# A change to a kernel

A Trainium2 kernel in raw Bass. Each change is traced through the code before it is run; then its result is given, and at the end why.

## The inputs

From the reference program:

~~~python
D_MODEL = 1024
BATCH = 1
SEQ = 2048
DEPTH = 2
CHUNK = 64
D_MIX = D_MODEL
N_GROUPS = 4
GROUP_W = D_MIX // N_GROUPS
HEAD_DIM = 64
N_HEADS_G = GROUP_W // HEAD_DIM
FOX_BLOCK = 128
SWA_WINDOW = 128
SWA_CHUNKS = SWA_WINDOW // CHUNK
SWA_KV_HEADS = 2
KV_W = SWA_KV_HEADS * HEAD_DIM
RWKV_LORA = 64
RWKV_PRE = 3 * GROUP_W + 2 * RWKV_LORA
CONV_WIDTH = 3
ROPE_THETA = 10000.0
EPS = 1e-6
RWKV_LN_EPS = 64e-5
IN_COLS = (GROUP_W, GROUP_W, GROUP_W, N_HEADS_G, GROUP_W,
           RWKV_PRE, GROUP_W,
           GROUP_W, KV_W, KV_W, GROUP_W,
           GROUP_W, GROUP_W, GROUP_W, GROUP_W)
D_IN = 3 * GROUP_W + N_HEADS_G + GROUP_W + RWKV_PRE + GROUP_W + GROUP_W + 2 * KV_W + GROUP_W + 4 * GROUP_W
kernel_name = "hybrid_fox_rwkv7_swa_shortconv_trunk"
_drawn_inputs = setup_inputs
def setup_inputs(seed: int = 0) -> dict:
    key = jax.random.key(seed)
    ks = jax.random.split(key, 24)
    f32 = jnp.float32
    L = DEPTH
    def nrm(k, shape, scale):
        return jax.random.normal(k, shape, f32) * scale
    return {
        "x": nrm(ks[0], (BATCH, SEQ, D_MODEL), 1.0),
        "norm_g": 1.0 + nrm(ks[1], (L, D_MODEL), 0.02),
        "w_in": nrm(ks[2], (L, D_MODEL, D_IN), D_MODEL ** -0.5),
        "fox_b_f": 2.0 + nrm(ks[3], (L, N_HEADS_G), 0.5),
        "fox_q_norm": 1.0 + nrm(ks[4], (L, HEAD_DIM), 0.02),
        "fox_k_norm": 1.0 + nrm(ks[5], (L, HEAD_DIM), 0.02),
        "rwkv_mu": jax.random.uniform(ks[6], (L, RWKV_PRE), f32),
        "rwkv_w0": -3.0 + nrm(ks[7], (L, GROUP_W), 0.5),
        "rwkv_w_up": nrm(ks[8], (L, RWKV_LORA, GROUP_W), 0.1 * RWKV_LORA ** -0.5),
        "rwkv_a0": nrm(ks[9], (L, GROUP_W), 0.1),
        "rwkv_a_up": nrm(ks[10], (L, RWKV_LORA, GROUP_W), 0.5 * RWKV_LORA ** -0.5),
        "rwkv_k_k": 0.85 + nrm(ks[11], (L, GROUP_W), 0.05),
        "rwkv_k_a": 1.0 + nrm(ks[12], (L, GROUP_W), 0.05),
        "rwkv_r_k": nrm(ks[13], (L, N_HEADS_G, HEAD_DIM), 0.1),
        "rwkv_ln_g": 1.0 + nrm(ks[14], (L, GROUP_W), 0.02),
        "rwkv_ln_b": nrm(ks[15], (L, GROUP_W), 0.02),
        "swa_sinks": nrm(ks[16], (L, N_HEADS_G), 0.5),
        "swa_q_norm": 1.0 + nrm(ks[17], (L, HEAD_DIM), 0.02),
        "swa_k_norm": 1.0 + nrm(ks[18], (L, HEAD_DIM), 0.02),
        "conv_w": nrm(ks[19], (L, CONV_WIDTH, GROUP_W), CONV_WIDTH ** -0.5),
        "w_out": nrm(ks[20], (L, D_MIX, D_MODEL), D_MIX ** -0.5),
    }
def setup_inputs(seed=0):
    import zlib
    import numpy as np
    out = dict(_drawn_inputs(seed))
    spreads = {}
    factors = {'fox_q_norm': 8.0,
     'fox_k_norm': 8.0,
     'rwkv_w_up': 8.0,
     'rwkv_a0': 3.029,
     'rwkv_k_k': 4.39,
     'rwkv_ln_g': 7.222,
     'rwkv_ln_b': 6.724,
     'swa_sinks': 8.0,
     'swa_q_norm': 8.0,
     'swa_k_norm': 8.0}
    for name, (base, spread) in spreads.items():
        noise = np.random.default_rng([zlib.crc32(name.encode()), seed]).standard_normal(out[name].shape)
        drawn = base * np.exp(spread * noise) if base else spread * noise
        out[name] = __import__('jax').numpy.asarray(drawn.astype(out[name].dtype))
    for name, factor in factors.items():
        out[name] = (out[name] * factor).astype(out[name].dtype)
    return out
~~~

## The kernel

This version passes the check below. Parts that the changes do not touch are left out, as marked.

~~~python
import concourse.bass as bass
from concourse import mybir
from contextlib import ExitStack
import numpy as np
F32 = mybir.dt.float32
F32R = mybir.dt.float32r
BF16 = mybir.dt.bfloat16
ALU = mybir.AluOpType
ACT = mybir.ActivationFunctionType
AX = mybir.AxisListType
L, T, DM = 2, 2048, 1024
GW, HD, NH = 256, 64, 4
DIN = 3972
KC = DM // 128
TB = 512
NB = T // TB
NT = T // 128
PAD = 64
CH = 64
R_FQ, R_FK, R_FV, R_FF, R_FG = 0, 256, 512, 768, 772
# ... lines 21 to 37 left out
    def sb(self, n, shape, dt=F32):
        return self.ctx.enter_context(self.nc.sbuf_tensor(f"{self.name}_{n}", shape, dt))
    def ps(self, n, shape, dt=F32):
        return self.ctx.enter_context(self.nc.psum_tensor(f"{self.name}_{n}", shape, dt))
    def sem(self, n):
        self.sems.append(self.nc.alloc_semaphore(f"{self.name}_{n}"))
        return self.sems[-1]
# ... lines 45 to 47 left out
def phase_transpose(nc, consts, source, target, projT=None):
    with ExitStack() as ctx:
        to_channels = projT is not None
        P = Phase(nc, ctx, "lx" if to_channels else "sx")
        two = range(2)
        ident = P.sb("ident", [128, 128])
# ... lines 54 to 56 left out
        c_in, z_rdy, z_st = (P.sem(n) for n in ("c_in", "z_rdy", "z_st"))
        x_in, x_free, t_done, t_free, o_rdy, st = ([P.sem(f"{n}{q}") for q in two] for n in ("x_in", "x_free", "t_done", "t_free", "o_rdy", "st"))
        block = ctx.enter_context(nc.Block())
# ... lines 60 to 70 left out
            def store(t, q):
                sp.wait_ge(o_rdy[q], 1)
                sp.sem_inc(o_rdy[q], -1)
                sp.dma_start(tile(target, t, to_channels), xo[q][:]).then_inc(st[q], 16)
# ... lines 75 to 90 left out
        def _(pe):
            pe.wait_ge(c_in, 16)
            with pe.Fori(0, NT // 2) as i:
                for q in two:
                    pe.wait_ge(x_in[q], 16)
                    pe.sem_inc(x_in[q], -16)
                    pe.wait_ge(t_free[q], 1)
                    pe.sem_inc(t_free[q], -1)
                    for k in range(KC):
                        ins = nc.tensor.transpose(pt[q][:, k, :], xin[q][:, k, :], ident[:])
                    ins.then_inc(t_done[q], 1)
        @block.vector
        def _(v):
            if to_channels:
                nc.vector.memset(zero[:], 0.0).then_inc(z_rdy, 1)
            for q in two:
                v.sem_inc(x_free[q], 1)
                v.sem_inc(t_free[q], 1)
                v.sem_inc(st[q], 16)
            with v.Fori(0, NT // 2) as i:
                for q in two:
                    v.wait_ge(t_done[q], 1)
                    v.sem_inc(t_done[q], -1)
                    v.sem_inc(x_free[q], 1)
                    v.wait_ge(st[q], 16)
                    v.sem_inc(st[q], -16)
                    nc.vector.tensor_copy(xo[q][:], pt[q][:]).then_inc(o_rdy[q], 1)
                    v.drain().then_inc(t_free[q], 1)
class Projector:
    def __init__(self, P, nc, l, w_in, h_hi, h_lo, projT):
        self.nc, self.wl, self.h_hi, self.h_lo, self.projT = nc, lay(w_in, l), h_hi, h_lo, projT
# ... lines 122 to 126 left out
        self.raw_in, self.raw_free, self.whi_rdy = P.sem("raw_in"), P.sem("raw_free"), P.sem("whi_rdy")
# ... lines 128 to 151 left out
        M = self.nc.tensor.matmul
# ... lines 153 to 169 left out
    def evacuate(self, eng, copy, b, m=128):
# ... lines 171 to 176 left out
    def sp_store(self, sp, r, b, m=128):
# ... lines 178 to 182 left out
        P = Phase(nc, ctx, "pj")
        pars = P.sb("pars", [128, NPAR])
        ones = P.sb("ones", [128, 128])
# ... lines 186 to 193 left out
        block = ctx.enter_context(nc.Block())
# ... lines 195 to 203 left out
        def _(sp):
            sp.dma_start(pars[:], lay(par, l)).then_inc(s["c_in"], 16)
            sp.dma_start(ones[:], consts[:, 128:256]).then_inc(s["c_in"], 16)
            for i in range(NBX):
                sp.wait_ge(x_free[i % NX], 1)
                sp.sem_inc(x_free[i % NX], -1)
                sp.dma_start(xb[i % NX][:], xT[:, i * XB:(i + 1) * XB].rearrange("(k p) t -> p k t", p=128)).then_inc(x_in[i % NX], 16)
            for b in range(NB):
                J.sp_store(sp, R_FF, b, NH)
            def body(row, q, follows):
                for b in range(NB):
                    J.sp_store(sp, row, b)
            tiles(sp, body)
            for q in range(2):
                sp.wait_ge(J.stage_st[q], 16)
# ... lines 219 to 250 left out
        def _(pool):
            for q in range(NX):
                pool.sem_inc(x_free[q], 1)
            for i in range(NBX):
                for c in (0, HK):
                    dst = slice(i * XB, (i + 1) * XB)
                    pool.wait_ge(s["hi_rdy"], 1)
                    pool.sem_inc(s["hi_rdy"], -1)
                    ins = nc.gpsimd.tensor_tensor(h_lo[:, c:c + HK, dst], xb[i % NX][:, c:c + HK, :], h_hi[:, c:c + HK, dst].bitcast(F32), ALU.subtract)
                ins.then_inc(x_free[i % NX], 1)
                if i % 2 == 1:
                    pool.drain().then_inc(s["h_blk"], 1)
                if i == 0:
                    J.pool_weights(pool, 1, NH)
            tiles(pool, lambda row, q, follows: J.pool_weights(pool, q))
# ... lines 266 to 317 left out
assert sum(n for _, n in PREP_FILL) == sum(n for _, n in SCAN_FILL) == 3 * KC * NB
def units_done(plan, stage):
    unit, before = 3 * KC, 0
# ... lines 321 to 324 left out
def phase_rwkv_prep(nc, l, projT, par, lora, consts, rw, pend, w_in, h_hi, h_lo):
    with ExitStack() as ctx:
        P = Phase(nc, ctx, "rp")
        two = range(2)
# ... lines 329 to 338 left out
        th, sqk, rk, nrm, pp, pq = dif[0:64, 6, :], dif[:, 0:2, :], dif[:, 2:4, :], dif[:, 4:6, :], lw, cmp_
# ... lines 340 to 345 left out
        block = ctx.enter_context(nc.Block())
# ... lines 347 to 364 left out
            def put(i, n, buf, sem):
                sp.dma_start(rw[n * GW:(n + 1) * GW, bass.ds(i * PB, PB)].rearrange("(k p) t -> p k t", p=128), buf).then_inc(sem, 16)
# ... lines 367 to 370 left out
                sp.sem_inc(s["v_rdy"], -1)
# ... lines 372 to 418 left out
                v.sem_inc(s["t_rdy"], -1)
# ... lines 420 to 495 left out
        def _(pool):
            units(pool, lambda i, q, row, follows: J.pool_weights(pool, q))
        @block.tensor
        def _(pe):
            M = nc.tensor.matmul
# ... lines 501 to 528 left out
def phase_rwkv_scan(nc, l, rw, pend, consts, masks, mixT, w_in, projT, h_hi, h_lo):
    with ExitStack() as ctx:
        P = Phase(nc, ctx, "rs")
        two = range(2)
        ident = P.sb("ident", [128, 128])
# ... lines 534 to 546 left out
        S = P.sb("S", [64, 2, NH, 64])
# ... lines 548 to 554 left out
        sems = ("c_in", "tok", "n_rdy", "mb", "mk", "tok_ev", "d_rdy", "ak_rdy", "p2_m", "p2t_m", "p2_a", "p2_d", "s3a", "s3d", "p4_a", "p4t_d", "x2_d", "s4a", "s4d", "p8_a", "x3_d",
                "s5", "x4", "s6a", "s6d", "x4_a", "y_d", "s7", "x5", "s8a", "s8d", "x5_a", "y2_d", "s9", "x6", "q_m", "q_a", "wz_m", "wz_d", "g_m", "g_d", "s_m", "s_d", "s2_m", "s2_d", "y_m", "y_a", "y_st", "y_ev", "i_ok")
# ... lines 557 to 559 left out
        block = ctx.enter_context(nc.Block())
        rh = rw.rearrange("(n h c) t -> n c h t", h=NH, c=64)
        assert R_RG + NT * 128 == DIN
        def tiles(eng, body):
# ... lines 564 to 567 left out
        def _(sp):
# ... lines 569 to 571 left out
            def load(t, e):
                sp.wait_ge(in_free[e], 1)
                sp.sem_inc(in_free[e], -1)
                cols = bass.ds(t * 128, 128)
# ... lines 576 to 582 left out
            def store(t, row, e):
                for b in range(NB):
                    if b == NB - 1:
                        sp.wait_ge(s["y_a"], 1)
                        sp.sem_inc(s["y_a"], -1)
                        sp.dma_start(mixT[GW:2 * GW, bass.ds(t * 128, 128)].rearrange("(h c) t -> c h t", c=64), yst[:]).then_inc(s["y_st"], 16)
                    J.sp_store(sp, row, b)
# ... lines 590 to 601 left out
        def _(pool):
            tiles(pool, lambda t, row, e: J.pool_weights(pool, e))
        @block.tensor
        def _(pe):
            pe.wait_ge(s["c_in"], 48)
            pe.wait_ge(s["i_ok"], 1)
            M, Tr = nc.tensor.matmul, nc.tensor.transpose
# ... lines 609 to 633 left out
                pe.sem_inc(s["d_rdy"], -1)
# ... lines 635 to 767 left out
                V.tensor_tensor(E2[:], bank(0), mask(2), ALU.mult).then_inc(s["d_rdy"], 1)
# ... lines 769 to 813 left out
        def _(act):
# ... lines 815 to 818 left out
            C = nc.scalar.copy
# ... lines 820 to 826 left out
                act.sem_inc(s["tok"], -1)
# ... lines 828 to 877 left out
def phase_head_norm(nc, l, projT, par, consts, rope, fa):
    with ExitStack() as ctx:
        P = Phase(nc, ctx, "hn")
        tiles = [(r * 128, False) for r in range(4)] + [(R_SQ + r * 128, True) for r in range(3)]
        NX, NR = len(tiles), 2 * len(tiles)
# ... lines 883 to 891 left out
        f, g, one, F4 = P.sb("f", [4, T]), P.sb("g", [4, T]), P.sb("one", [4, T]), P.sb("F4", [4, 4, T])
# ... lines 893 to 897 left out
        block = ctx.enter_context(nc.Block())
# ... lines 899 to 918 left out
        def _(act):
            A = nc.scalar.activation
# ... lines 921 to 936 left out
            act.sem_inc(s["v_rdy"], -1)
# ... lines 938 to 941 left out
        def _(pe):
            M = nc.tensor.matmul
# ... lines 944 to 946 left out
            for j in range(NX):
                pe.wait_ge(sq_rdy[j % 2], 1)
                pe.sem_inc(sq_rdy[j % 2], -1)
                for c in range(0, T, TB):
                    ins = M(bk[0][0:NR, c:c + TB], gather[:, j, :], sq[j % 2][:, c:c + TB], start=(j == 0), stop=(j == NX - 1))
# ... lines 952 to 955 left out
            for n, (j, turn) in enumerate(steps):
                pe.wait_ge(s["bk_free"], 1)
                pe.sem_inc(s["bk_free"], -1)
                for c in range(0, T, TB):
# ... lines 960 to 965 left out
        def _(v):
# ... lines 967 to 970 left out
            V.tensor_scalar(f[:], f[:], pars[0:4, C_BF:C_BF + 1], None, ALU.add)
# ... lines 972 to 975 left out
            for c in (0, 4):
                V.tensor_scalar(gsc[:, c:c + 2], gsc[:, c:c + 2], HD ** -0.5, None, ALU.mult)
            V.memset(one[:], 1.0)
            V.memset(F4[:, 2:4, :], 1.0)
            v.wait_ge(s["e_rdy"], 1)
            v.sem_inc(s["e_rdy"], -1)
            V.scalar_tensor_tensor(f[:], f[:], 0.0, g[:], ALU.min, ALU.subtract)
            v.drain()
            V.tensor_tensor_scan(g[:], one[:], f[:], 0.0, ALU.mult, ALU.add).then_inc(s["cum_rdy"], 1)
            v.wait_ge(s["fhi_rdy"], 1)
            v.sem_inc(s["fhi_rdy"], -1)
            V.scalar_tensor_tensor(F4[:, 1, :], g[:], -1.0, F4[:, 0, :], ALU.mult, ALU.subtract).then_inc(s["F_rdy"], 1)
            v.wait_ge(s["ss_rdy"], 1)
            v.sem_inc(s["ss_rdy"], -1)
            V.tensor_scalar(rs[:], bk[0][0:NR, :], 1.0 / HD, EPS, ALU.mult, ALU.add).then_inc(s["v_rdy"], 1)
            v.drain().then_inc(s["bk_free"], 2)
            for n, (j, turn) in enumerate(steps):
                v.wait_ge(s["bk_rdy"], 1)
                v.sem_inc(s["bk_rdy"], -1)
                if turn:
# ... lines 996 to 1000 left out
                    V.tensor_tensor(x[j][:], x[j][:], cs[:, 0, :], ALU.mult)
                    v.drain()
                    V.tensor_tensor(x[j][:], x[j][:], sw[:], ALU.add).then_inc(s["o_rdy"], 1)
                else:
                    V.scalar_tensor_tensor(x[j][:], x[j][:], gsc[:, j:j + 1], bk[n % 2][:], ALU.mult, ALU.mult).then_inc(s["bk_free"], 1)
                    if not tiles[j][1]:
                        v.drain().then_inc(s["o_rdy"], 1)
def phase_fox(nc, l, projT, fa, consts, mixT):
    with ExitStack() as ctx:
# ... lines 1010 to 1200 stand in the diff
            v.wait_ge(s["c_in"], 32)
# ... lines 1202 to 1297 stand in the diff
        KW = 192
        ident, pars = P.sb("ident", [128, 128]), P.sb("pars", [128, NPAR])
        mks = P.sb("mks", [128, 2, KW])
        cur = P.sb("cur", [128, KW])
        two = range(2)
        q, k, vc = ([P.sb(f"{n}{e}", [64, w, c]) for e in two] for n, w, c in (("q", NH, 128), ("k", 2, KW), ("vc", 2, KW)))
        va, vb = [P.sb(f"va{e}", [128, 2, HD]) for e in two], [P.sb(f"vb{e}", [64, 2, HD]) for e in two]
        sc, pb = ([P.sb(f"{n}{e}", [128, NH, KW]) for e in two] for n in ("sc", "pb"))
        mx, nm, es, ls = ([P.sb(f"{n}{e}", [128, NH]) for e in two] for n in ("mx", "nm", "es", "ls"))
        pa_t, pb_t = P.sb("pa_t", [128, NH, 128]), P.sb("pb_t", [64, NH, 128])
        on, yo = [P.sb(f"on{e}", [128, NH * HD]) for e in two], [P.sb(f"yo{e}", [128, 2, 128]) for e in two]
        raw = [P.sb(f"raw{e}", [128, TB]) for e in two]
        S = P.ps("S", [128, 2, 512])
        TA, TB_, O, V_, OT = P.ps("TA", [128, 512]), P.ps("TB", [64, 512]), P.ps("O", [128, 512]), P.ps("V", [128, 512]), P.ps("OT", [128, 512])
        names = ("c_in", "s_rdy", "s_free", "v_tr", "v_ev", "m_rdy", "p_rdy", "t_rdy", "tt_rdy", "ta_d", "tb_a", "o_rdy", "on_rdy", "ot_rdy", "ot_free")
        s = {n: P.sem(n) for n in names}
        s_in, in_free, yo_rdy, yo_st, raw_in, raw_free = ([P.sem(f"{n}{e}") for e in two] for n in ("in", "in_free", "yo_rdy", "yo_st", "raw_in", "raw_free"))
        block = ctx.enter_context(nc.Block())
        assert KC == NT // 2
        def loop(eng, first, body):
# ... lines 1318 to 1320 left out
            with eng.Fori(1, NT // 2 - 1) as i:
                body(i * 2, 0, True)
                body(i * 2 + 1, 1, True)
            body(NT - 2, 0, True)
            body(NT - 1, 1, False)
        @block.sync
        def _(sp):
            sp.dma_start(ident[:], consts[:, 0:128]).then_inc(s["c_in"], 16)
            sp.dma_start(pars[:], lay(par, l)).then_inc(s["c_in"], 16)
            sp.dma_start(mks[:], masks[:, 768:768 + 2 * KW].rearrange("p (k t) -> p k t", k=2)).then_inc(s["c_in"], 16)
            def load(t, e):
                sp.wait_ge(in_free[e], 1)
                sp.sem_inc(in_free[e], -1)
                sp.dma_start(q[e][:], projT[R_SQ:R_SQ + GW, bass.ds(t * 128 + PAD, 128)].rearrange("(h c) t -> c h t", c=64)).then_inc(s_in[e], 16)
                sp.dma_start(k[e][:], projT[R_SK:R_SK + 128, bass.ds(t * 128 + (PAD - CH), KW)].rearrange("(h c) t -> c h t", c=64)).then_inc(s_in[e], 16)
                sp.dma_start(vc[e][:], projT[R_SV:R_SV + 128, bass.ds(t * 128 + (PAD - CH), KW)].rearrange("(h c) t -> c h t", c=64)).then_inc(s_in[e], 16)
            def store(t, e):
                sp.wait_ge(yo_rdy[e], 1)
                sp.sem_inc(yo_rdy[e], -1)
                sp.dma_start(mixT[2 * GW:3 * GW, bass.ds(t * 128, 128)].rearrange("(k p) t -> p k t", p=128), yo[e][:]).then_inc(yo_st[e], 16)
            def weights(k, q):
                sp.wait_ge(raw_free[q], 1)
                sp.sem_inc(raw_free[q], -1)
                sp.dma_start(raw[q][:], lay(w_out, l)[bass.ds(k * 128, 128), q * TB:(q + 1) * TB]).then_inc(raw_in[q], 16)
            load(0, 0)
            load(1, 1)
            with sp.Fori(0, NT // 2 - 1) as i:
                for e in two:
                    load(i * 2 + (2 + e), e)
                    weights(i, e)
                    store(i * 2 + e, e)
            for e in two:
                weights(KC - 1, e)
                store(NT - 2 + e, e)
            for e in two:
                sp.wait_ge(yo_st[e], 16)
        @block.gpsimd
        def _(pool):
            for q in two:
                pool.sem_inc(raw_free[q], 1)
            with pool.Fori(0, KC) as k:
                for q in two:
                    hi, lo = (w[:, bass.ds(k, 1), q * TB:(q + 1) * TB].rearrange("p a n -> p (a n)") for w in (wo_hi, wo_lo))
                    pool.wait_ge(raw_in[q], 16)
                    pool.sem_inc(raw_in[q], -16)
                    nc.gpsimd.tensor_copy(hi, raw[q][:])
                    pool.drain()
                    nc.gpsimd.tensor_tensor(lo, raw[q][:], hi.bitcast(F32), ALU.subtract).then_inc(raw_free[q], 1)
        @block.tensor
        def _(pe):
            M, Tr = nc.tensor.matmul, nc.tensor.transpose
# ... lines 1372 to 1398 left out
                pe.sem_inc(s["p_rdy"], -1)
# ... lines 1400 to 1434 left out
                v.sem_inc(s["s_rdy"], -1)
# ... lines 1436 to 1453 left out
                v.sem_inc(s["t_rdy"], -1)
# ... lines 1455 to 1467 left out
        def _(act):
            A = nc.scalar.activation
# ... lines 1470 to 1481 left out
                act.sem_inc(s["m_rdy"], -1)
# ... lines 1483 to 1496 left out
def phase_out(nc, l, projT, rw, par, consts, mixT, xT, wo_hi, wo_lo):
    with ExitStack() as ctx:
        P = Phase(nc, ctx, "ou")
        two = range(2)
# ... lines 1501 to 1516 left out
        block = ctx.enter_context(nc.Block())
# ... lines 1518 to 1525 left out
        def _(sp):
            sp.dma_start(pars[:], lay(par, l)).then_inc(s["c_in"], 16)
            sp.dma_start(bones[:], consts[:, 256:384]).then_inc(s["c_in"], 16)
            def load_block(i, q):
                cols = bass.ds(i * TB, TB)
# ... lines 1531 to 1544 left out
            def body(i, q, follows, load):
                cols = bass.ds(i * TB, TB)
# ... lines 1547 to 1566 left out
        def _(act):
            A = nc.scalar.activation
# ... lines 1569 to 1573 left out
                act.sem_inc(s["v_rdy"], -1)
# ... lines 1575 to 1592 left out
        def _(pool):
            for q in two:
                pool.sem_inc(y_free[q], 1)
            def body(i, q, follows, load):
                for c in range(0, KC, 2):
                    pool.wait_ge(s["hi_rdy"], 1)
                    pool.sem_inc(s["hi_rdy"], -1)
                    nc.gpsimd.tensor_tensor(m_lo[:, c:c + 2, :], y[q][:, c:c + 2, :], m_hi[:, c:c + 2, :].bitcast(F32), ALU.subtract).then_inc(s["lo_rdy"], 1)
                pool.drain().then_inc(y_free[q], 1)
            blocks(pool, body)
        @block.tensor
        def _(pe):
            M = nc.tensor.matmul
# ... lines 1606 to 1691 left out
                V.tensor_scalar(sq[:], pv[:], 1.0 / HD, LN_EPS, ALU.mult, ALU.add).then_inc(s["v_rdy"], 1)
# ... lines 1693 to 1721 left out
def hybrid_trunk(nc, x, w_in, w_out, par, lora, consts, masks, rope, out, layers=L, debug=None):
    def dram(n, shape):
        return nc.dram_tensor(n, shape, F32, kind="ExternalOutput" if debug else "Internal").ap()
    xT, mixT = dram("xT", (DM, T)), dram("mixT", (DM, T))
    projT = dram("projT", (DIN, PAD + T))
    rw, pend, fa = dram("rw", (6 * GW, T)), dram("pend", (GW, T // CH)), dram("fa", (4 * NH, T))
    phase_transpose(nc, consts, x, xT, projT)
    with nc.Fori(0, layers) as l:
# ... lines 1730 to 1735 left out
        with nc.sbuf_tensor("wo_hi", [128, KC, DM], F32R) as wo_hi, nc.sbuf_tensor("wo_lo", [128, KC, DM], F32R) as wo_lo:
# ... lines 1737 to 1742 left out
    same = lambda n: (i[:, None] // n) == (i[None, :] // n)
# ... lines 1744 to 1778 left out
def kernel(**inputs):
# ... lines 1780 to 1789 left out
    args = [nc.dram_tensor(n, v.shape, F32, kind="ExternalInput").ap() for n, v in feeds.items()]
    args.append(nc.dram_tensor("out", (T, DM), F32, kind="ExternalOutput").ap())
# ... lines 1792 to 1794 left out
~~~

## The check

Each version is built for the chip and then run in the instruction-level simulator with its race detector on. The run must end, and the outputs must be finite and agree with the reference within bounds. A version can fail by a data race, a semaphore race, a deadlock, NaN or inf, wrong values, a read of memory that it has not written, or a refusal by the build. The simulator fills memory that was never written with NaN and refuses most reads of bytes that still belong to an earlier tile.

## Change 1, to the kernel above

~~~diff
--- before.py
+++ after.py
@@ -1010,191 +1010,207 @@
         P = Phase(nc, ctx, "fx")
         two = range(2)
         NQ, QT = T // TB, TB // 128
-        KX = HD + 4
+        NR = 2 * NQ
+        KX = HD + 3
         ident, cm = P.sb("ident", [128, 128]), P.sb("cm", [128, 128])
         identb, cmb = P.sb("identb", [128, 128], BF16), P.sb("cmb", [128, 128], BF16)
-        rq, rk = ([P.sb(f"{n}{h}", [HD, T]) for h in two] for n in ("rq", "rk"))
-        rv = P.sb("rv", [128, T])
+        ones = P.sb("ones", [128, HD])
+        rq, rk = ([P.sb(f"{n}{h}", [HD, 2, TB]) for h in two] for n in ("rq", "rk"))
+        rv = P.sb("rv", [128, 2, TB])
         Q1, K1 = ([[P.sb(f"{n}{p}{h}", [128, T], F32R) for h in two] for p in two] for n in ("qa", "ka"))
         Q2, K2 = ([[P.sb(f"{n}{p}{h}", [KX, T], F32R) for h in two] for p in two] for n in ("qb", "kb"))
         vs = [P.sb(f"vs{p}", [128, NT, 128]) for p in two]
         NP = 3
         prob = [P.sb(f"prob{q}", [128, 2, TB]) for q in range(NP)]
-        nm, ls = ([P.sb(f"{n}{p}", [128, 2, NT, NQ]) for p in two] for n in ("nm", "ls"))
-        dd, ee = P.sb("dd", [128, 2, QT, NQ]), P.sb("ee", [128, 2, QT, NQ])
-        mx, sm, nl = (P.sb(n, [128, 2 * QT, 1]) for n in ("mx", "sm", "nl"))
+        sumd, sump = ([P.sb(f"{n}{e}", [128, 2, TB]) for e in two] for n in ("sumd", "sump"))
+        nm = [P.sb(f"nm{p}", [128, 2, NT, NQ]) for p in two]
         LS = P.sb("LS", [128, 2 * QT, KX])
+        rl = P.sb("rl", [128, TB])
         yo = P.sb("yo", [128, 2, TB])
-        SS = [P.ps(f"SS{q}", [128, TB]) for q in two]
-        ST = [P.ps(f"ST{q}", [128, 2, TB]) for q in two]
+        SS = [P.ps(f"SS{q}", [128, 2, TB]) for q in two]
+        ST = [P.ps(f"ST{h}", [128, TB]) for h in two]
         O, LT = P.ps("O", [128, TB]), P.ps("LT", [128, TB])
-        names = ("c_in", "c_rdy", "a_split", "d_split", "p_split", "s_rdy", "m_rdy", "x_done", "d_rdy", "e_rdy", "sum_rdy", "ln_rdy", "nl_rdy", "lse_rdy",
-                 "lt_rdy", "lt_free", "l_rdy", "v_rdy", "t_rdy", "p_rdy", "pv_done", "o_free", "yo_rdy")
+        names = ("c_in", "c_rdy", "a_split", "d_split", "p_split", "s_rdy", "m_rdy", "x_rdy",
+                 "lt_rdy", "lt_free", "l_rdy", "v_rdy", "t_rdy", "p_rdy", "pv_done", "add_d", "add_p", "rl_rdy", "o_free", "rl_free", "yo_rdy")
         s = {n: P.sem(n) for n in names}
-        raw_in = [P.sem(f"raw_in{b}") for b in range(NQ)]
-        yo_st = [P.sem(f"yo_st{q}") for q in two]
+        raw_in, v_in, yo_st = ([P.sem(f"{n}{b}") for b in two] for n in ("raw_in", "v_in", "yo_st"))
         block = ctx.enter_context(nc.Block())
-        stat = [(Q, t, c, h) for Q in range(NQ) for t in range(QT * Q, QT * Q + QT) for c in range(Q + 1) for h in two]
-        main = [(Q, j) for Q in range(NQ) for j in range(QT * Q + QT)]
-        NS, NM = len(stat), len(main)
-        LEAD = 40
+        stat = [[(t, c) for t in range(QT * Q, QT * Q + QT) for c in range(Q + 1)] for Q in range(NQ)]
+        keys = [QT * Q + QT for Q in range(NQ)]
         def width(t, c):
             return min(TB, (t + 1) * 128 - c * TB)
         def plan():
-            order, pending, done = [], [], [0, 0]
-            def put(*e):
-                order.append(e)
-                for w in [w for w in pending if w[0] <= len(order)]:
-                    pending.remove(w)
-                    put(*w[1])
-            def stats(p, upto):
-                while done[p] < min(upto, NS):
-                    n = done[p]
-                    Q = stat[n][0]
-                    if n == 0 or stat[n - 1][0] != Q:
-                        put("v", p, Q)
-                    put("s", p, n)
-                    done[p] += 1
-                    if p == 0 and Q + 1 < NQ and n == 3 + stat.index((Q, QT * Q, 0, 0)):
-                        put("r", 0, Q + 1)
-                    if done[p] == NS or stat[done[p]][0] != Q:
-                        at = len(order)
-                        pending.extend((at + w, (k, p, Q)) for k, w in (("x", 2), ("y", 5), ("z", 8), ("l", 12)))
-            put("r", 0, 0)
-            stats(0, LEAD)
-            for p in two:
-                for n, (Q, j) in enumerate(main):
-                    while any(w[1] == ("l", p, Q) for w in pending):
-                        put(*pending.pop(0)[1])
-                    put("m", p, n)
-                    stats(p, LEAD + 2 * (n + 1))
-                    if p == 0 and n >= 6 and n % 3 == 0 and n < 6 + 3 * NQ:
-                        put("r", 1, (n - 6) // 3)
-                    if p == 0 and n >= NM - LEAD // 2:
-                        stats(1, 2 * (n + 1) - 2 * NM + LEAD)
-            return order
+            order = [("r", 0, 0), ("v", 0, 0)] + [("s", 0, n) for n in range(len(stat[0]))] + [("x", 0, 0), ("r", 1, 0), ("l", 0, 0)]
+            for R in range(NR):
+                beside = []
+                if R + 1 < NR:
+                    beside = [("v", R + 1, 0)] + [("s", R + 1, n) for n in range(len(stat[(R + 1) % NQ]))] + [("x", R + 1, 0)]
+                n = keys[R % NQ]
+                for j in range(n):
+                    order.append(("m", R, j))
+                    if R > 0 and j == 1:
+                        order.append(("o", R - 1, 0))
+                    if R > 0 and j == 3:
+                        order.append(("u", R - 1, 0))
+                    if j == 1 and R + 2 < NR:
+                        order.append(("r", R + 2, 0))
+                    order.extend(beside[len(beside) * j // n:len(beside) * (j + 1) // n])
+                if R + 1 < NR:
+                    order.append(("l", R + 1, 0))
+            return order + [("o", NR - 1, 0), ("u", NR - 1, 0)]
         order = plan()
         lt_n = {}
-        for k, p, x in order:
-            for h in (two if k == "l" else (0,) if k == "v" else ()):
-                lt_n[k, p, x, h] = len(lt_n) + 1
+        for k, R, x in order:
+            for h in (two if k == "l" else (0,) if k in "vu" else ()):
+                lt_n[k, R, h] = len(lt_n) + 1
+        tiles = [(R, j) for R in range(NR) for j in range(keys[R % NQ])]
+        last = [sum(keys[r % NQ] for r in range(R + 1)) for R in range(NR)]
+        def by_pool(n):
+            R, j = tiles[n]
+            return R % NQ > 0 and j % 2 == 1
+        adds_p = [sum(by_pool(i) for i in range(n + 1)) for n in range(len(tiles))]
+        adds_d = [n + 1 - adds_p[n] for n in range(len(tiles))]
         @block.sync
         def _(sp):
             sp.dma_start(ident[:], consts[:, 0:128]).then_inc(s["c_in"], 16)
             sp.dma_start(cm[:], consts[:, 1024:1152]).then_inc(s["c_in"], 16)
-            for p in two:
-                for b in range(NQ):
-                    cols, tok = slice(b * TB, (b + 1) * TB), slice(PAD + b * TB, PAD + (b + 1) * TB)
-                    if p:
-                        sp.wait_ge(s["a_split"], b + 1)
-                        sp.wait_ge(s["d_split"], b + 1)
-                        sp.wait_ge(s["p_split"], b + 1)
-                        sp.wait_ge(s["lt_rdy"], lt_n["v", 0, b, 0])
-                    for h in two:
-                        r = (2 * p + h) * HD
-                        sp.dma_start(rq[h][:, cols], projT[R_FQ + r:R_FQ + r + HD, tok]).then_inc(raw_in[b], 16)
-                        sp.dma_start(rk[h][:, cols], projT[R_FK + r:R_FK + r + HD, tok]).then_inc(raw_in[b], 16)
-                        sp.dma_start(K2[p][h][HD:KX, cols].bitcast(F32), fa[4 * (2 * p + h):4 * (2 * p + h) + 4, cols]).then_inc(raw_in[b], 16)
-                    sp.dma_start(rv[:, cols], projT[R_FV + 2 * p * HD:R_FV + 2 * p * HD + 128, tok]).then_inc(raw_in[b], 16)
-            for p in two:
-                for Q in range(NQ):
-                    cols = slice(Q * TB, (Q + 1) * TB)
-                    sp.wait_ge(s["yo_rdy"], p * NQ + Q + 1)
-                    sp.dma_start(mixT[2 * p * HD:2 * p * HD + 128, cols], yo[:, Q % 2]).then_inc(yo_st[Q % 2], 16)
+            def store(R):
+                p, Q = R // NQ, R % NQ
+                sp.wait_ge(s["yo_rdy"], R + 1)
+                sp.dma_start(mixT[2 * p * HD:2 * p * HD + 128, Q * TB:(Q + 1) * TB], yo[:, R % 2]).then_inc(yo_st[R % 2], 16)
+            for R in range(NR):
+                p, b = R // NQ, R % NQ
+                cols, tok = slice(b * TB, (b + 1) * TB), slice(PAD + b * TB, PAD + (b + 1) * TB)
+                if R > 1:
+                    sp.wait_ge(s["a_split"], R - 1)
+                    sp.wait_ge(s["d_split"], R - 1)
+                    sp.wait_ge(s["p_split"], R - 1)
+                for h in two:
+                    r = (2 * p + h) * HD
+                    sp.dma_start(rq[h][:, R % 2], projT[R_FQ + r:R_FQ + r + HD, tok]).then_inc(raw_in[R % 2], 16)
+                    sp.dma_start(rk[h][:, R % 2], projT[R_FK + r:R_FK + r + HD, tok]).then_inc(raw_in[R % 2], 16)
+                    sp.dma_start(K2[p][h][HD:KX, cols].bitcast(F32), fa[4 * (2 * p + h):4 * (2 * p + h) + 3, cols]).then_inc(raw_in[R % 2], 16)
+                if R > 1:
+                    sp.wait_ge(s["lt_rdy"], lt_n["v", R - 2, 0])
+                sp.dma_start(rv[:, R % 2], projT[R_FV + 2 * p * HD:R_FV + 2 * p * HD + 128, tok]).then_inc(v_in[R % 2], 16)
+                if R > 3:
+                    store(R - 4)
+            for R in range(NR - 4, NR):
+                store(R)
             for q in two:
                 sp.wait_ge(yo_st[q], 16 * NQ)
         @block.gpsimd
         def _(pool):
             G = nc.gpsimd
+            G.memset(ones[:], 1.0)
             G.memset(LS[:], 1.0)
             pool.drain()
             for p in two:
                 for h in two:
                     G.tensor_copy(Q2[p][h][HD:KX, :], LS[HD:KX, 0, 0:1].to_broadcast([KX - HD, T]))
             pool.drain().then_inc(s["c_rdy"], 1)
-            n = 0
-            for k, p, x in order:
+            nt = 0
+            for k, R, x in order:
+                p, Q = R // NQ, R % NQ
                 if k == "r":
-                    pool.wait_ge(raw_in[x], 112 * (p + 1))
+                    pool.wait_ge(raw_in[R % 2], 96 * (R // 2 + 1))
+                    pool.drain()
                     for h in two:
-                        ins = G.tensor_copy(Q2[p][h][0:HD, x * TB:(x + 1) * TB], rq[h][:, x * TB:(x + 1) * TB])
+                        ins = G.tensor_copy(Q1[p][h][HD:128, Q * TB:(Q + 1) * TB], rq[h][:, R % 2])
                     ins.then_inc(s["p_split"], 1)
-                if k == "z":
-                    if n > 0:
-                        pool.wait_ge(s["l_rdy"], n)
-                    n += 1
-                    pool.wait_ge(s["nl_rdy"], n)
-                    G.tensor_copy(LS[:, :, HD + 2:HD + 3].bitcast(F32R), nl[:])
-                    pool.drain()
-                    G.tensor_tensor(LS[:, :, HD + 3:KX], nl[:], LS[:, :, HD + 2:HD + 3], ALU.subtract).then_inc(s["lse_rdy"], 1)
+                if k == "m":
+                    if by_pool(nt):
+                        lo = max(0, x - QT * Q) * 128
+                        pool.wait_ge(s["p_rdy"], 2 * (nt + 1))
+                        pool.drain()
+                        if x == 1:
+                            if R > 2:
+                                pool.wait_ge(s["lt_rdy"], lt_n["u", R - 2, 0])
+                            G.tensor_copy(sump[R % 2][:], prob[nt % NP][:]).then_inc(s["add_p"], 1)
+                        else:
+                            G.tensor_tensor(sump[R % 2][:, :, lo:TB], sump[R % 2][:, :, lo:TB], prob[nt % NP][:, :, lo:TB], ALU.add).then_inc(s["add_p"], 1)
+                    nt += 1
         @block.tensor
         def _(pe):
             M, Tr = nc.tensor.matmul, nc.tensor.transpose
             pe.wait_ge(s["c_in"], 32)
             pe.wait_ge(s["c_rdy"], 2)
-            ns = nt = nl_ = no = 0
+            ns = nt = 0
             late = None
-            def values(p, n, i):
-                Q, j = main[n]
+            def values(R, j, i):
+                p, Q = R // NQ, R % NQ
                 lo = max(0, j - QT * Q) * 128
-                pe.wait_ge(s["p_rdy"], i + 1)
-                if j == 0 and p + Q > 0:
-                    pe.wait_ge(s["o_free"], p * NQ + Q)
+                pe.wait_ge(s["p_rdy"], 2 * (i + 1))
+                if j == 0 and R > 0:
+                    pe.wait_ge(s["o_free"], R)
                 for h in two:
-                    ins = M(O[64 * h:64 * h + 64, lo:TB], vs[p][:, j, 64 * h:64 * h + 64], prob[i % NP][:, h, lo:TB], start=(j == 0), stop=(j == QT * Q + QT - 1))
+                    ins = M(O[64 * h:64 * h + 64, lo:TB], vs[p][:, j, 64 * h:64 * h + 64], prob[i % NP][:, h, lo:TB], start=(j == 0), stop=(j == keys[Q] - 1))
                 ins.then_inc(s["pv_done"], 1)
-            for k, p, x in order:
+            for k, R, x in order:
+                p, Q = R // NQ, R % NQ
                 if k == "v":
-                    pe.wait_ge(raw_in[x], 112 * (p + 1))
-                    if lt_n[k, p, x, 0] > 1:
-                        pe.wait_ge(s["lt_free"], lt_n[k, p, x, 0] - 1)
+                    pe.wait_ge(v_in[R % 2], 16 * (R // 2 + 1))
+                    if lt_n[k, R, 0] > 1:
+                        pe.wait_ge(s["lt_free"], lt_n[k, R, 0] - 1)
                     for j in range(QT):
-                        ins = Tr(LT[:, j * 128:(j + 1) * 128], rv[:, (QT * x + j) * 128:(QT * x + j + 1) * 128], ident[:])
+                        ins = Tr(LT[:, j * 128:(j + 1) * 128], rv[:, R % 2, j * 128:(j + 1) * 128], ident[:])
                     ins.then_inc(s["lt_rdy"], 1)
-                    pe.wait_ge(s["d_split"], p * NQ + x + 1)
-                    pe.wait_ge(s["p_split"], p * NQ + x + 1)
                 if k == "s":
-                    Q, t, c, h = stat[x]
+                    t, c = stat[Q][x]
                     w = width(t, c)
-                    a, b = slice(t * 128, (t + 1) * 128), slice(c * TB, c * TB + w)
+                    if x == 0:
+                        pe.wait_ge(s["a_split"], R + 1)
+                        pe.wait_ge(raw_in[R % 2], 96 * (R // 2 + 1))
                     if ns > 1:
-                        pe.wait_ge(s["x_done"], ns - 1)
-                    M(SS[ns % 2][:, 0:w], Q1[p][h][:, a], K1[p][h][:, b], start=True, stop=False)
-                    ins = M(SS[ns % 2][:, 0:w], Q2[p][h][0:HD + 2, a], K2[p][h][0:HD + 2, b], start=False, stop=(c < Q))
-                    if c == Q:
-                        ins = M(SS[ns % 2][:, w - 128:w], identb[:], cmb[:], start=False, stop=True)
+                        pe.wait_ge(s["m_rdy"], ns - 1)
+                    for h in two:
+                        ins = M(SS[ns % 2][:, h, 0:w], Q2[p][h][0:HD + 2, t * 128:(t + 1) * 128], K2[p][h][0:HD + 2, c * TB:c * TB + w], start=True, stop=(c < Q))
+                        if c == Q:
+                            ins = M(SS[ns % 2][:, h, w - 128:w], identb[:], cmb[:], start=False, stop=True)
                     ins.then_inc(s["s_rdy"], 1)
                     ns += 1
                 if k == "l":
-                    nl_ += 1
-                    pe.wait_ge(s["lse_rdy"], nl_)
+                    pe.wait_ge(s["x_rdy"], R + 1)
                     for h in two:
-                        pe.wait_ge(s["lt_free"], lt_n[k, p, x, h] - 1)
+                        pe.wait_ge(s["lt_free"], lt_n[k, R, h] - 1)
                         for j in range(QT):
                             ins = Tr(LT[0:KX, j * 128:(j + 1) * 128], LS[:, QT * h + j, :], ident[:])
                         ins.then_inc(s["lt_rdy"], 1)
                 if k == "m":
-                    Q, j = main[x]
-                    lo = max(0, j - QT * Q) * 128
-                    diag = j >= QT * Q
-                    if j == 0:
-                        no += 1
-                        pe.wait_ge(s["l_rdy"], no)
-                        pe.wait_ge(s["v_rdy"], no)
-                    if nt > 1:
-                        pe.wait_ge(s["p_rdy"], nt - 1)
+                    lo = max(0, x - QT * Q) * 128
+                    diag = x >= QT * Q
+                    if x == 0:
+                        pe.wait_ge(s["d_split"], R + 1)
+                        pe.wait_ge(s["p_split"], R + 1)
+                        pe.wait_ge(s["l_rdy"], R + 1)
+                        pe.wait_ge(s["v_rdy"], R + 1)
                     for h in two:
-                        o, a, b = ST[nt % 2][:, h, lo:TB], slice(j * 128, (j + 1) * 128), slice(Q * TB + lo, (Q + 1) * TB)
+                        if nt > 0:
+                            pe.wait_ge(s["p_rdy"], 2 * nt - 1 + h)
+                        o, a, b = ST[h][:, lo:TB], slice(x * 128, (x + 1) * 128), slice(Q * TB + lo, (Q + 1) * TB)
                         M(o, K1[p][h][:, a], Q1[p][h][:, b], start=True, stop=False)
                         ins = M(o, K2[p][h][:, a], Q2[p][h][:, b], start=False, stop=not diag)
                         if diag:
-                            ins = M(ST[nt % 2][:, h, lo:lo + 128], cmb[:], identb[:], start=False, stop=True)
-                    ins.then_inc(s["t_rdy"], 1)
+                            ins = M(ST[h][:, lo:lo + 128], cmb[:], identb[:], start=False, stop=True)
+                        ins.then_inc(s["t_rdy"], 1)
                     if late is not None:
                         values(*late)
-                    late = (p, x, nt)
+                    late = (R, x, nt)
                     nt += 1
-            values(*late)
+                if k == "o" and R == NR - 1:
+                    values(*late)
+                if k == "u":
+                    n = last[R] - 1
+                    pe.wait_ge(s["add_d"], adds_d[n])
+                    if Q > 0:
+                        pe.wait_ge(s["add_p"], adds_p[n])
+                    pe.wait_ge(s["lt_free"], lt_n[k, R, 0] - 1)
+                    for h in two:
+                        ins = M(LT[64 * h:64 * h + 64, :], ones[:], sumd[R % 2][:, h, :], start=True, stop=(Q == 0))
+                    if Q > 0:
+                        for h in two:
+                            ins = M(LT[64 * h:64 * h + 64, :], ones[:], sump[R % 2][:, h, :], start=False, stop=True)
+                    ins.then_inc(s["lt_rdy"], 1)
         @block.vector
         def _(v):
             V = nc.vector
@@ -1202,96 +1218,105 @@
             V.tensor_copy(identb[:], ident[:])
             V.tensor_copy(cmb[:], cm[:])
             v.drain().then_inc(s["c_rdy"], 1)
-            ns = nr = nz = 0
+            ns = nt = 0
             late = None
-            def out(p, Q):
-                v.wait_ge(s["pv_done"], p * NM + main.index((Q, QT * Q + QT - 1)) + 1)
-                if p * NQ + Q > 1:
-                    v.wait_ge(yo_st[Q % 2], 16 * ((p * NQ + Q) // 2))
-                v.drain()
-                V.tensor_copy(yo[:, Q % 2], O[:]).then_inc(s["o_free"], 1)
-                v.drain().then_inc(s["yo_rdy"], 1)
-            for k, p, x in order:
+            def add(R, j, i):
+                if by_pool(i):
+                    return
+                Q = R % NQ
+                lo = max(0, j - QT * Q) * 128
+                v.wait_ge(s["p_rdy"], 2 * (i + 1))
+                if j == 0:
+                    if R > 1:
+                        v.wait_ge(s["lt_rdy"], lt_n["u", R - 2, 0])
+                    V.tensor_copy(sumd[R % 2][:], prob[i % NP][:]).then_inc(s["add_d"], 1)
+                else:
+                    v.drain()
+                    V.tensor_tensor(sumd[R % 2][:, :, lo:TB], sumd[R % 2][:, :, lo:TB], prob[i % NP][:, :, lo:TB], ALU.add).then_inc(s["add_d"], 1)
+            for k, R, x in order:
+                p, Q = R // NQ, R % NQ
                 if k == "r":
-                    nr += 1
-                    c = slice(x * TB, (x + 1) * TB)
-                    v.wait_ge(s["a_split"], nr)
+                    c = slice(Q * TB, (Q + 1) * TB)
+                    v.wait_ge(s["a_split"], R + 1)
                     for h in two:
-                        V.tensor_tensor(Q1[p][h][HD:128, c], rq[h][:, c], Q1[p][h][0:HD, c].bitcast(F32), ALU.subtract)
-                        ins = V.tensor_tensor(K2[p][h][0:HD, c], rk[h][:, c], K1[p][h][0:HD, c].bitcast(F32), ALU.subtract)
+                        V.tensor_tensor(Q1[p][h][0:HD, c], rq[h][:, R % 2], Q2[p][h][0:HD, c].bitcast(F32), ALU.subtract)
+                        ins = V.tensor_tensor(K1[p][h][HD:128, c], rk[h][:, R % 2], K2[p][h][0:HD, c].bitcast(F32), ALU.subtract)
                     ins.then_inc(s["d_split"], 1)
                 if k == "v":
-                    v.wait_ge(s["lt_rdy"], lt_n[k, p, x, 0])
-                    V.tensor_copy(vs[p][:, QT * x:QT * x + QT, :], LT[:].rearrange("p (j c) -> p j c", j=QT)).then_inc(s["lt_free"], 1)
+                    v.wait_ge(s["lt_rdy"], lt_n[k, R, 0])
+                    V.tensor_copy(vs[p][:, QT * Q:QT * Q + QT, :], LT[:].rearrange("p (j c) -> p j c", j=QT)).then_inc(s["lt_free"], 1)
                     v.drain().then_inc(s["v_rdy"], 1)
                 if k == "s":
-                    Q, t, c, h = stat[x]
+                    t, c = stat[Q][x]
                     v.wait_ge(s["s_rdy"], ns + 1)
-                    V.tensor_reduce(nm[p][:, h, t, c:c + 1], SS[ns % 2][:, 0:width(t, c)], AX.X, ALU.max, negate=True).then_inc(s["m_rdy"], 1)
+                    V.tensor_reduce(nm[p][:, :, t, c:c + 1], SS[ns % 2][:, :, 0:width(t, c)], AX.X, ALU.max, negate=True).then_inc(s["m_rdy"], 1)
                     ns += 1
                 if k == "x":
-                    n4 = nm[p][:, :, QT * x:QT * x + QT, 0:x + 1]
+                    if R > 0:
+                        v.wait_ge(s["lt_rdy"], lt_n["l", R - 1, 1])
                     v.drain()
-                    V.tensor_reduce(mx[:].rearrange("p (h t) o -> p h (t o)", h=2), n4, AX.X, ALU.min)
+                    V.tensor_reduce(LS[:, :, HD + 2:KX].rearrange("p (h t) o -> p h (t o)", h=2), nm[p][:, :, QT * Q:QT * Q + QT, 0:Q + 1], AX.X, ALU.min).then_inc(s["x_rdy"], 1)
+                if k == "m":
+                    if late is not None:
+                        add(*late)
+                    late = (R, x, nt)
+                    nt += 1
+                if k == "o":
+                    if R == NR - 1:
+                        add(*late)
+                    v.wait_ge(s["pv_done"], last[R])
+                    if R > 1:
+                        v.wait_ge(yo_st[R % 2], 16 * (R // 2))
+                    V.tensor_copy(yo[:, R % 2], O[:]).then_inc(s["o_free"], 1)
+                if k == "u":
+                    v.wait_ge(s["rl_rdy"], R + 1)
                     v.drain()
-                    V.tensor_tensor(dd[:, :, :, 0:x + 1], n4, mx[:].rearrange("p (h t) o -> p h t o", h=2).to_broadcast([128, 2, QT, x + 1]), ALU.subtract).then_inc(s["d_rdy"], 1)
-                if k == "y":
-                    v.wait_ge(s["e_rdy"], nz + 1)
-                    V.tensor_tensor(ee[:, :, :, 0:x + 1], ee[:, :, :, 0:x + 1], ls[p][:, :, QT * x:QT * x + QT, 0:x + 1], ALU.mult)
-                    v.drain()
-                    V.tensor_reduce(sm[:].rearrange("p (h t) o -> p h (t o)", h=2), ee[:, :, :, 0:x + 1], AX.X, ALU.add).then_inc(s["sum_rdy"], 1)
-                if k == "z":
-                    v.wait_ge(s["ln_rdy"], nz + 1)
-                    if nz:
-                        v.wait_ge(s["lse_rdy"], nz)
-                    nz += 1
-                    V.tensor_tensor(nl[:], mx[:], sm[:], ALU.subtract).then_inc(s["nl_rdy"], 1)
+                    V.tensor_tensor(yo[:, R % 2], yo[:, R % 2], rl[:], ALU.mult).then_inc(s["rl_free"], 1)
+                    v.drain().then_inc(s["yo_rdy"], 1)
+        @block.scalar
+        def _(act):
+            A = nc.scalar.activation
+            nc.scalar.preload_act_table_set("natural_log_exp_and_others")
+            nt = 0
+            late = None
+            def inverse(R):
+                act.wait_ge(s["lt_rdy"], lt_n["u", R, 0])
+                if R > 0:
+                    act.wait_ge(s["rl_free"], R)
+                A(rl[:], LT[:], ACT.Ln).then_inc(s["lt_free"], 1)
+                act.drain()
+                A(rl[:], rl[:], ACT.Exp, scale=-1.0).then_inc(s["rl_rdy"], 1)
+            for k, R, x in order:
+                p, Q = R // NQ, R % NQ
+                c = slice(Q * TB, (Q + 1) * TB)
+                if k == "r":
+                    act.wait_ge(raw_in[R % 2], 96 * (R // 2 + 1))
+                    if R == 0:
+                        act.wait_ge(s["c_rdy"], 2)
+                    for h in two:
+                        A(Q2[p][h][0:HD, c], rq[h][:, R % 2], ACT.Copy)
+                        A(K2[p][h][0:HD, c], rk[h][:, R % 2], ACT.Copy)
+                    for h in two:
+                        A(K1[p][h][0:HD, c], rk[h][:, R % 2], ACT.Copy)
+                    act.drain().then_inc(s["a_split"], 1)
                 if k == "l":
                     for h in two:
-                        v.wait_ge(s["lt_rdy"], lt_n[k, p, x, h])
-                        ins = V.tensor_copy(Q2[p][h][HD:KX, x * TB:(x + 1) * TB], LT[HD:KX, :])
-                        ins.then_inc(s["lt_free"], 1)
-                    v.drain().then_inc(s["l_rdy"], 1)
+                        act.wait_ge(s["lt_rdy"], lt_n[k, R, h])
+                        A(Q2[p][h][HD:KX, c], LT[HD:KX, :], ACT.Copy).then_inc(s["lt_free"], 1)
+                    act.drain().then_inc(s["l_rdy"], 1)
                 if k == "m":
-                    if late is not None:
-                        out(*late)
-                    late = (p, main[x][0]) if main[x][1] == QT * main[x][0] + QT - 1 else None
-            out(*late)
-        @block.scalar
-        def _(act):
-            A, C = nc.scalar.activation, nc.scalar.copy
-            nc.scalar.preload_act_table_set("natural_log_exp_and_others")
-            ns = nt = nz = 0
-            for k, p, x in order:
-                if k == "r":
-                    c = slice(x * TB, (x + 1) * TB)
-                    act.wait_ge(raw_in[x], 112 * (p + 1))
-                    for h in two:
-                        A(Q1[p][h][0:HD, c], rq[h][:, c], ACT.Copy)
-                        A(K1[p][h][0:HD, c], rk[h][:, c], ACT.Copy)
-                        A(K1[p][h][HD:128, c], rk[h][:, c], ACT.Copy)
-                    act.drain().then_inc(s["a_split"], 1)
-                if k == "s":
-                    Q, t, c, h = stat[x]
-                    act.wait_ge(s["m_rdy"], ns + 1)
-                    A(SS[ns % 2][:, 0:width(t, c)], SS[ns % 2][:, 0:width(t, c)], ACT.Exp, bias=nm[p][:, h, t, c:c + 1], accum_out=ls[p][:, h, t, c:c + 1]).then_inc(s["x_done"], 1)
-                    ns += 1
-                if k == "x":
-                    nz += 1
-                    act.wait_ge(s["d_rdy"], nz)
-                    A(ee[:, :, :, 0:x + 1], dd[:, :, :, 0:x + 1], ACT.Exp, scale=-1.0)
-                    act.drain().then_inc(s["e_rdy"], 1)
-                if k == "y":
-                    act.wait_ge(s["sum_rdy"], nz)
-                    A(sm[:], sm[:], ACT.Ln).then_inc(s["ln_rdy"], 1)
-                if k == "m":
-                    Q, j = main[x]
-                    lo = max(0, j - QT * Q) * 128
-                    act.wait_ge(s["t_rdy"], nt + 1)
+                    lo = max(0, x - QT * Q) * 128
                     if nt >= NP:
                         act.wait_ge(s["pv_done"], nt - NP + 1)
-                    A(prob[nt % NP][:, :, lo:TB], ST[nt % 2][:, :, lo:TB], ACT.Exp).then_inc(s["p_rdy"], 1)
+                        act.wait_ge(s["add_d"], adds_d[nt - NP])
+                        if adds_p[nt - NP]:
+                            act.wait_ge(s["add_p"], adds_p[nt - NP])
+                    for h in two:
+                        act.wait_ge(s["t_rdy"], 2 * nt + 1 + h)
+                        A(prob[nt % NP][:, h, lo:TB], ST[h][:, lo:TB], ACT.Exp).then_inc(s["p_rdy"], 1)
                     nt += 1
+                if k == "u":
+                    inverse(R)
 def phase_swa(nc, l, projT, par, consts, masks, mixT, w_out, wo_hi, wo_lo):
     with ExitStack() as ctx:
         P = Phase(nc, ctx, "sw")
~~~

### Trace

1. The hunks in order.
- Allocation: `KX` becomes 67. `rq`, `rk`, `rv` become two-slot rings. `ones`, `sumd`, `sump`, `rl` are new, and `ls`, `dd`, `ee`, `mx`, `sm`, `nl` go. `SS` becomes two [128,2,512] tiles and `ST` two [128,512] tiles.
- Semaphores: `raw_in`, `v_in` per slot; `x_rdy`, `add_d`, `add_p`, `rl_rdy`, `rl_free` added.
- `plan` is rewritten over `R` = 0..7 with kinds r, v, s, x, l, m, o, u.
- SP: loads and interleaved stores.
- Pool: the q-hi copy and odd-tile sums. PE: hi-only statistics and the `u` matmuls. Vector: sums, max, output scaling. ACT: splits, `l` copy, per-head Exp, reciprocal.

2. Space. PSUM: `SS` 2×2 banks, `ST` 2, `O` 1, `LT` 1, together 8 of 8. SBUF per partition: Q1, K1, Q2, K2 131072; `rq`/`rk` 16384; `rv` 4096; `vs` 16384; `prob` 12288; sums 16384; `nm` 1024; `LS` 8·67·4 = 2144; `rl` 2048; `yo` 4096; ident, cm 1024; bf16 pair 512; `ones` 256. The total is 207712 bytes, about 202.8 KiB. The old list sums to about 206 KiB, so the phase shrinks and fits.

3. Algebra. K1 is [k hi; k lo] and Q1 is [q lo; q hi], so their product is khi·qlo + klo·qhi. K2·Q2 adds khi·qhi plus three rows. The K2 rows are `fa` rows 0..2: the two parts of the negated cumulative sum, and 1 (`V.memset(F4[:, 2:4, :], 1.0)`). The Q2 rows are 1, 1 and the negated maximum. The score is complete up to a per-query constant, which cancels on division by the sum.

4. Can the approximate maximum overflow Exp? The statistics use hi parts only, and the maximum is rounded on its way into the F32R `Q2`. Normalised q and k with gains near 8 give scores of at most some hundreds. The lost parts amount to a fraction of one, and the rounding is shared by every key of a query. The sum stays near or above 1, so Ln and Exp are finite.

5. First trips of the loads. Each `R` posts 6·16 = 96 on `raw_in[R % 2]`; waits are 96, 96, 192, 192, up to 384. Load 2 waits for all three splits ≥ 1, so slot 0 of `rq`/`rk` is free. Could load R+2 satisfy a wait meant for R? Its issue follows the splits of R, which follow the full 96. PE's extra wait comes after `a_split`, so its threshold is already met. `rv` reload waits for `lt_rdy` of `v` R-2, whose transposes read it. This closes.

6. Who writes the split operands? ACT writes Q2, K2 and K1 hi and drains before `a_split`. Vector subtracts after it, both inputs starting at partition 0. Pool writes `Q1[p][h][HD:128, ...]` from `rq` partitions 0..63. Each partition range that holds a hi or lo part has one writer. PE takes `a_split` R+1 and `raw_in` before statistics, and `d_split`, `p_split`, `l_rdy`, `v_rdy` R+1 before the first main tile. The Pool copy changes start partition from 0 to 64; the Trainium skill describes cores by their partitions and names no refusal of such a copy, so a small doubt remains.

7. Statistics ring. PE waits `m_rdy` ≥ ns-1 before reusing `SS[ns % 2]`; at ns = 2 that is 1. Each head has its own bank, with start on the first matmul. Vector reduces [128,2,w] to [128,2,1]. The unchanged style fixed both [128,w] to [128,1] and [128,2,4,n] to [128,2,4], so the element count is the likely criterion. For Q = 3, t = 12: widths 512, 512, 512, 128, and `nm` 0:4 is written before `x` reads it.

8. `x` and `l`. `x` writes column 66 of `LS` after `lt_rdy` of the earlier `l` second head, so PE has finished reading. Initial `LS` ones come from Pool before `c_rdy`, PE waits 2, and Vector is behind `s_rdy`. The output rearrange merges (t o), with t stride 67 and o of size 1. The sliding-window code also merges a size-1 dim of unequal stride (`p a n -> p (a n)`), so refusal is possible but unlikely.

9. `LT` turns. `lt_n` counts v, l0, l1, u in plan order. PE waits `lt_free` one below its number before each reuse. Vector frees v, ACT frees l0, l1 and u with its Ln, one increment each. Two engines raise `lt_free`, but PE does not issue the next turn until the previous release, so their increments are ordered. In `u`, both heads start in separate quadrants and then accumulate; the zero region per bank × quadrant in the Trainium skill's PSUM page keeps the two groups apart.

10. Main ring. For tile nt, head h, PE needs `p_rdy` ≥ 2nt-1+h: tile 1 head 0 needs 1, head 1 needs 2, the exact releases of each `ST[h]`. ACT waits `t_rdy` 2nt+1+h. At nt = 3, `prob[0]` waits `pv_done` 1, `add_d` 1. At nt = 6 it needs tile 3's sum, adds_d[3] = 4. For R = 1, tile 5 (j = 1) belongs to Pool, so nt = 8 waits `add_p` 1. All readers are covered.

11. Partial sums. j = 0 copies the full `sumd` (lo = 0 for every Q). Pool's j = 1 exists only for Q > 0, where lo = 0 as well. Later additions begin at lo and drain first. Slot reuse at R = 2 waits for `u` 0; Pool skips the wait at R = 2, but `sump[0]` is unused at R = 0. At R = 3 it waits for `u` 1. No NaN column is left.

12. Does the late work close a cycle? PE at m(R,1) runs values(R,0), waiting `o_free` R. Vector reaches `o` R-1 after m(R,1), needing `pv_done` of the last R-1 tile, which PE issued in m(R,0), and p_rdy of (R,0). `u` R-1 follows m(R,3) and needs sums completed at m(R,0). For the final R, both late operations run at `o` before `u` 7. No cycle forms.

13. Output and SP. `o` R waits for store R-2, which SP issues in iteration R+2 after splits R and `v` R, both earlier in the plan than `o` R. Stores 4..7 follow the loop. Each `yo_st` ends at 4·16 = 64 = 16·NQ. `rl` is rewritten only after `rl_free` R. Vector drains between the `yo` copy and its product, and again before `yo_rdy`.

14. Weighing. No race, count error or deadlock follows from the steps. The riskiest new access is `prob` reuse with three readers, closed by `act.wait_ge(s["add_p"], adds_p[nt - NP])` beside the `pv_done` and `add_d` waits. What remains is builder acceptance of the strided rearrange and the shifted Pool copy. The forecast is a pass.

Verdict before the run: it passes the check (chance of passing: 80 in 100).

### Result

The version passed the check.

## Why change 1 passed

A near version failed with a data race:

~~~text
RaceCondition: Serialization hazard (Pool instruction with Q7 core 0 writing SBUF partitions 64-79 then Pool instruction with Q7 core 4 writing SBUF partitions 64-79): the earlier instruction is Pool instruction #65 and engine Pool is only synchronized with Pool instructions through #63 when the current instruction issues; two Q7 cores both reading, or both writing, the same 16 SBUF partitions at the same time can corrupt data and hang the Pool engine (seen on trn2 hardware). Make the Pool engine wait for the earlier instruction's completion before it issues the current one.
Earlier instruction:
[cut]
~~~

From that version to this one:

~~~diff
--- before.py
+++ after.py
@@ -1115,4 +1115,5 @@
                 if k == "r":
                     pool.wait_ge(raw_in[R % 2], 96 * (R // 2 + 1))
+                    pool.drain()
                     for h in two:
                         ins = G.tensor_copy(Q1[p][h][HD:128, Q * TB:(Q + 1) * TB], rq[h][:, R % 2])
@@ -1122,4 +1123,5 @@
                         lo = max(0, x - QT * Q) * 128
                         pool.wait_ge(s["p_rdy"], 2 * (nt + 1))
+                        pool.drain()
                         if x == 1:
                             if R > 2:
@@ -1127,5 +1129,4 @@
                             G.tensor_copy(sump[R % 2][:], prob[nt % NP][:]).then_inc(s["add_p"], 1)
                         else:
-                            pool.drain()
                             G.tensor_tensor(sump[R % 2][:, :, lo:TB], sump[R % 2][:, :, lo:TB], prob[nt % NP][:, :, lo:TB], ALU.add).then_inc(s["add_p"], 1)
                     nt += 1
~~~

The place most easily broken is on the Pool queue. The change makes Pool copy q into `Q1[p][h][HD:128, ...]`, an output that starts at partition 64, and it interleaves those copies with additions on `sump`, whose operands start at partition 0. Since the Q7 cores are counted from the operand's start partition, core 0 writes partitions 64-79 in the copy, while core 4 writes 64-79 in a `sump` instruction. Different bytes do not help: the message's rule is that two cores both reading, or both writing, the same 16 partitions at once can corrupt data and hang the engine.

What keeps it right is `pool.drain()` after `pool.wait_ge(raw_in[R % 2], ...)` and again after `pool.wait_ge(s["p_rdy"], 2 * (nt + 1))`, before either branch. The drains cover both directions, sum then copy and copy then sum.

The near version had no drain in `r` and drained only in the `else` branch. Its message has core 0 writing 64-79 first and core 4 second, so the earlier instruction is likely a q copy and the later one likely the `sump` copy at `x == 1`, the undrained branch. The two q copies of one `r` share a start partition, so they need no drain between them.

On a chip. No chip run of this version is shown, and a pass in the simulator leaves that open.

The trace in hindsight. The forecast was right, but the trace missed the deciding risk. Step 6 looked at the shifted Pool copy only for legality and found "no refusal of such a copy"; it never compared its core map with the `sump` instructions, and no step names the two new Pool drains as the guard. Step 11's "drain first" concerns the sums alone.

Step 14 is false in calling "`prob` reuse with three readers" the riskiest new access, though the waits it quotes do close that reuse: the near version failed on Pool ordering, which the two drains close.

Step 4 rested on an estimate of score size. The pass settles, for this build and simulator, the doubts on the strided rearrange, the shifted copy and the approximate maximum.

To carry over. When a change gives Pool compute instructions operands with different start partitions, map each Q7 core from the operand's start and check for a drain or completion wait between neighbours whose different cores read, or write, the same 16 partitions.
